# A change to a kernel

A Trainium2 kernel in Tile. Each change is traced through the code before it is run; then its result is given, and at the end why.

## The inputs

From the reference program:

~~~python
D_MODEL = 1024
BATCH = 1
SEQ = 256
DEPTH = 1
MEM_LEN = 256
MOBA_HEADS = 8
MOBA_HEAD_DIM = 64
MOBA_BLOCK = 256
MOBA_TOPK = 3
FOX_HEADS = 8
FOX_HEAD_DIM = 64
MEM_HEADS = 4
MEM_HEAD_DIM = 128
Q_BLOCK = 128
ROPE_THETA = 500000.0
ROPE_FRACTION_DIV = 4
N_BRANCHES = 3
D_FF = ((-((-8 * D_MODEL) // 3)) + 255) // 256 * 256
NORM_EPS = 1e-6
MOBA_WIDTH = MOBA_HEADS * MOBA_HEAD_DIM
FOX_WIDTH = FOX_HEADS * FOX_HEAD_DIM
MEM_WIDTH = MEM_HEADS * MEM_HEAD_DIM
IN_SIZES = (MOBA_WIDTH,) * 3 + (FOX_WIDTH,) * 3 + (FOX_HEADS, MEM_WIDTH) + (D_MODEL,) * N_BRANCHES
D_IN = sum(IN_SIZES)
DEPTH_2 = 2
N_MIXERS = 4
N_HEADS = 8
HEAD_DIM = D_MODEL // N_HEADS
ROPE_THETA_2 = 10000.0
HG_CHUNK = 64
DA_HALF = HEAD_DIM // 2
NSA_GROUPS = 2
NSA_HPG = N_HEADS // NSA_GROUPS
CMP_BLOCK = 32
CMP_STRIDE = 16
SLC_BLOCK = 64
SLC_TOPK = 16
WINDOW = 512
NSA_Q_BLOCK = 64
D_FF_2 = 2816
N_EXPERTS = 8
TOP_K = 2
D_FF_EXPERT = 3584
MOE_BLOCK = 128
LN_EPS = 1e-5
NEG = -1e30
FORCE = 1e9
def setup_inputs(seed=0):
    out = dict(first_inputs(seed))
    for name, value in second_inputs(seed + 1).items():
        if name != "x":
            out[name + "_2"] = value
    return out
def setup_inputs(seed=0):
    import zlib
    import numpy as np
    out = dict(_drawn_inputs(seed))
    spreads = {}
    factors = {'g_q_moba': 3.436,
     'g_k_moba': 3.294,
     'g_q_fox': 2.888,
     'g_k_fox': 3.195,
     'g_q_mem': 7.426,
     'g_k_mem': 5.38,
     'g_mem': 3.672,
     'hg_lb_2': 8.0,
     'hg_norm_g_2': 8.0,
     'da_norm_g_2': 8.0}
    for name, (base, spread) in spreads.items():
        noise = np.random.default_rng([zlib.crc32(name.encode()), seed]).standard_normal(out[name].shape)
        drawn = base * np.exp(spread * noise) if base else spread * noise
        out[name] = jnp.asarray(drawn.astype(out[name].dtype))
    for name, factor in factors.items():
        out[name] = (out[name] * factor).astype(out[name].dtype)
    return out
~~~

## The kernel

This version passes the check below. Parts that the changes do not touch are left out, as marked.

~~~python
import math
from contextlib import ExitStack
import numpy as np
import concourse.bass as bass
import concourse.tile as tile
from concourse import mybir
from concourse._compat import with_exitstack
F32 = mybir.dt.float32
F32R = mybir.dt.float32r
BF16 = mybir.dt.bfloat16
U32 = mybir.dt.uint32
I32 = mybir.dt.int32
AF = mybir.ActivationFunctionType
ALU = mybir.AluOpType
AX = mybir.AxisListType
PSUM = bass.MemoryType.PSUM
D = 1024
S = 256
KD = D // 128
DFF = 2816
NE = 8
DFE = 3584
NCH = DFE // 512
NEG = -1e30
RAW, HI, LO, LAG = 2, 4, 4, 2
PRIO, PIECES, PM = 400, 2, 2
QK, ROPE, AVD, AVH = 1, 0, 1, 2
LAM_INIT = 0.8 - 0.6 * math.exp(-0.3 * 1)
ALPHA = 4.0 ** 0.25
MS = {mybir.EngineType.Activation, mybir.EngineType.DVE}
LOGEXP = "natural_log_exp_and_others"
C_ID, C_ONES, C_MISC, C_KEEP = 0, 128, 256, 288
C_F1, C_COSM, C_SINM, C_CAUS, C_F1E = 288, 288, 304, 320, 448
C_HM, C_HME = 448, 768
C_DA, C_COSD, C_SIND, C_DAE = 768, 768, 832, 896
C_RT, C_STRI, C_IOTA, C_N = 896, 896, 1024, 1152
P_QM, P_KM, P_QF, P_KF, P_QC, P_KC, P_HN, P_DN, P_BF, P_LAM, P_LB, P_RG, P_N = 0, 1, 2, 3, 4, 5, 6, 7, 8, 9, 13, 37, 69
def constants():
    c = np.zeros((128, C_N), np.float32)
    p = np.arange(128)
    pos = np.arange(S, dtype=np.float32)
    c[p, C_ID + p] = 1.0
    c[:, C_ONES:C_ONES + 128] = 1.0
    inv_m = (1.0 / (np.float32(500000.0) ** (np.arange(8, dtype=np.float32) * np.float32(2.0) / np.float32(16)))).astype(np.float32)
    inv_d = (np.float32(10000.0) ** (-np.arange(32, dtype=np.float32) / np.float32(32))).astype(np.float32)
    ang_m = (pos[None, :] * inv_m[:, None]).astype(np.float32)
    ang_d = (pos[None, :] * inv_d[:, None]).astype(np.float32)
    for t in range(2):
        tk = slice(t * 128, t * 128 + 128)
        c[:, C_COSM + 8 * t:C_COSM + 8 * t + 8] = np.cos(ang_m[:, tk]).T
        c[:, C_SINM + 8 * t:C_SINM + 8 * t + 8] = np.sin(ang_m[:, tk]).T
        c[:, C_COSD + 32 * t:C_COSD + 32 * t + 32] = np.cos(ang_d[:, tk]).T
        c[:, C_SIND + 32 * t:C_SIND + 32 * t + 32] = np.sin(ang_d[:, tk]).T
    c[:, C_STRI:C_STRI + 128] = (p[:, None] < p[None, :])
    c[:, C_IOTA:C_IOTA + 128] = p[None, :]
    c[:, C_CAUS:C_CAUS + 128] = np.where(p[None, :] <= p[:, None], 0.0, NEG)
    for i, b in enumerate((32, 16, 8, 4, 2)):
# ... lines 58 to 68 stand in the diff
    return c
def params(i):
    t = np.zeros((128, P_N), np.float32)
    for col, name in ((P_QM, "g_q_moba"), (P_KM, "g_k_moba"), (P_QF, "g_q_fox"), (P_KF, "g_k_fox")):
        t[0:64, col] = i[name][0]
        t[64:128, col] = i[name][0]
    t[:, P_QC] = i["g_q_mem"][0]
# ... lines 76 to 83 stand in the diff
    t[:, P_RG + 16:P_RG + 32] = i["g_k_moba"][0][0:16]
    return t
def plan():
    out = []
    def cols8(w, c0, n):
        out.extend((w, None, 0, 8, c, 256) for c in range(c0, c0 + n, 256))
    def cols4(w, c0, n, rows=D):
        out.extend((w, None, k, 4, c, 512) for c in range(c0, c0 + n, 512) for k in range(0, rows, 512))
    def rows2(w, r0=0, n=D):
        out.extend((w, None, k, 2, 0, D) for k in range(r0, r0 + n, 256))
    def ffn(g, u, d):
        for f in range(0, DFF, 256):
            cols8(g, f, 256)
            cols8(u, f, 256)
            if f:
                rows2(d, f - 256, 256)
        rows2(d, DFF - 256, 256)
    cols4("w_mem_kv", 512, 512)
    cols4("w_mem_kv", 0, 512)
    cols4("w_in", 3080, 512)
    cols4("w_in", 0, 1024)
    cols4("w_in", 1024, 512)
    cols8("w_in", 5640, 1024)
    cols4("w_br_mem", 0, 1024, 512)
    cols4("w_in", 1536, 1024)
    cols4("w_in", 2560, 512)
    cols8("w_in", 3592, 1024)
    cols4("w_br_moba", 0, 1024, 512)
    cols8("w_in", 4616, 1024)
    cols4("w_br_fox", 0, 1024, 512)
    rows2("w_out")
    ffn("w_gate", "w_up", "w_down")
    cols4("hg_w_in_2", 0, 512)
    cols8("hg_w_in_2", 1024, 512)
    cols4("hg_w_in_2", 2048, 512)
    for c in (512, 1536):
        cols8("hg_w_in_2", c, 512)
    cols4("hg_w_in_2", 2560, 512)
    cols8("hg_w_in_2", 3072, 1024)
    rows2("hg_w_out_2")
    ffn("ffn_w_gate_2", "ffn_w_up_2", "ffn_w_down_2")
    for c in (0, 1024, 512, 1536, 2048, 2560):
        cols4("da_w_in_2", c, 512)
    rows2("da_w_out_2")
    first = len(out)
    for e in range(NE):
        for c in range(NCH + 1):
            if c < NCH:
                out.extend((w, e, k, 4, c * 512, 512) for w in ("moe_w_gate_2", "moe_w_up_2") for k in (0, 512))
            if c:
                out.extend(("moe_w_down_2", e, (c - 1) * 512, 4, n, 512) for n in (0, 512))
    return out, first
class Stream:
    def __init__(self, nc, src, kinds, raw, hi, lo):
        self.nc, self.src, self.kinds = nc, src, kinds
        self.rings = {"r": list(raw), "h": list(hi), "l": list(lo)}
        self.turn = {"r": 0, "h": 0, "l": 0}
        self.loaded, self.parts = {}, {}
        self.first = plan()[1]
        self.seek(0)
# ... lines 144 to 163 left out
    def _split(self):
# ... lines 165 to 168 left out
        for c in range(0, 2048, n):
            hc, lc, tc = (a[:, c:c + n] for a in (h, l, t))
            self.nc.scalar.activation(out=hc, in_=tc, func=AF.Copy)
            self.nc.vector.tensor_tensor(lc, tc, hc.bitcast(F32), op=ALU.subtract)
        self.parts[self.n_split] = (h, l)
# ... lines 174 to 177 left out
    def get(self, ahead=None):
        self.ahead(len(self.rings["h"]) if ahead is None else ahead + 1)
        k = self.kinds[self.n_use][3]
        h, l = self.parts.pop(self.n_use)
# ... lines 182 to 184 left out
def tile_kernel(ctx: ExitStack, tc: tile.TileContext, cst, par, wst, x, mem, g_mix, g_mem, g_ffn, w_forget,
                moe_w_router, ln_g, ln_b, out):
    nc = tc.nc
    V, A, T = nc.vector, nc.scalar, nc.tensor
# ... lines 189 to 198 left out
    def pa(name="pa"):
        return psA.tile([128, 512], F32, tag="A", name=name)
    def pb(name="pb"):
        return psB.tile([128, 512], F32, tag="B", name=name)
# ... lines 203 to 205 left out
    f1 = c1.enter_context(tc.tile_pool(name="f1", bufs=1))
    cs = const.tile([128, C_KEEP], F32, name="cs")
    pr = const.tile([128, P_N], F32, name="pr")
# ... lines 209 to 211 left out
    cf = f1.tile([128, C_F1E - C_F1], F32, name="cf")
    memt = f1.tile([128, 2, D], F32, tag="mg", name="memt")
    wf = f1.tile([128, KD, 8], F32, name="wf")
    def bcast(sp, row):
        t = sp.tile([128, D], F32, tag="gb", name="gb", bufs=2)
# ... lines 217 to 219 left out
        for c, row in enumerate((ln_g, ln_b)):
# ... lines 221 to 223 left out
    warm = f1.tile([128, 128], BF16, name="warm")
    V.memset(warm, 0.0)
    def busy(n):
        ps = pb("warm")
        for _ in range(n):
# ... lines 229 to 231 left out
    gb_mem = bcast(f1, g_mem)
    nc.sync.dma_start(out=cs, in_=cst[:, 0:C_KEEP])
    ident = cs[:, C_ID:C_ID + 128]
    ones = cs[:, C_ONES:C_ONES + 128]
    rot = cs[:, C_MISC + 18:C_MISC + 19]
    plain = cs[:, C_MISC + 19:C_MISC + 20]
# ... lines 238 to 240 left out
    def rstd_begin(ms, scale, eps):
        v, r = (sm.tile([128, 1], F32, tag=n, name=n, bufs=4) for n in ("nv", "nr"))
        V.tensor_scalar(out=v, in0=ms, scalar1=scale, scalar2=eps, op0=ALU.mult, op1=ALU.add)
        A.activation(out=r, in_=v, func=AF.Ln)
        A.activation(out=r, in_=r, func=AF.Exp, scale=-0.5)
        return v, r
    def rstd_end(v, r):
        w = sm.tile([128, 1], F32, tag="nw", name="nw", bufs=4)
        V.scalar_tensor_tensor(out=w, in0=v, scalar=r, in1=r, op0=ALU.mult, op1=ALU.mult)
        V.tensor_scalar(out=w, in0=w, scalar1=-0.5, scalar2=1.5, op0=ALU.mult, op1=ALU.add)
        V.tensor_tensor(w, w, r, op=ALU.mult)
        return w
    def inv_sqrt(m, eps, between):
        v, r, w = (mo.tile([128, 2], F32, name=n) for n in ("iv", "ir", "iw"))
        i = mo.tile([128, 2], I32, name="ii")
        V.tensor_scalar(out=v, in0=m, scalar1=eps, scalar2=None, op0=ALU.add)
        V.tensor_scalar(out=i, in0=v.bitcast(I32), scalar1=1, scalar2=None, op0=ALU.logical_shift_right)
        V.tensor_scalar(out=i, in0=i, scalar1=-1.0, scalar2=float(0x5f3759df), op0=ALU.mult, op1=ALU.add)
        r0 = i.bitcast(F32)
        for step in range(4):
# ... lines 261 to 265 left out
            V.scalar_tensor_tensor(out=r, in0=w, scalar=1.5, in1=r0, op0=ALU.add, op1=ALU.mult)
# ... lines 267 to 269 left out
    def evac_split(hi, lo, ps):
        A.activation(out=hi, in_=ps, func=AF.Copy)
        V.tensor_tensor(lo, ps, hi.bitcast(F32), op=ALU.subtract)
    def new_x():
        return (act.tile([128, KD, S], F32R, tag="xh", name="xh"), act.tile([128, KD, S], F32R, tag="xl", name="xl"))
    def to_fm(X, src, t, c, bank):
        ps = bank("tp").rearrange("p (k c) -> p k c", k=4)
        for k in range(4):
            T.transpose(ps[:, k], src[:, k * 128:k * 128 + 128], ident)
        r, tk = slice(4 * c, 4 * c + 4), slice(t * 128, t * 128 + 128)
        return lambda: evac_split(X[0][:, r, tk], X[1][:, r, tk], ps)
    def mm3(ps, pairs, first=True, last=True, late=1, mid=None):
        n = len(pairs)
        for i, ((ah, al), (bh, bl)) in enumerate(pairs):
            T.matmul(ps, ah, bh, start=first and i == 0, stop=False)
            if late:
                T.matmul(ps, al, bh, start=False, stop=False)
            else:
                T.matmul(ps, ah, bl, start=False, stop=False)
        if mid is not None:
            mid()
        for i, ((ah, al), (bh, bl)) in enumerate(pairs):
            if late:
                T.matmul(ps, ah, bl, start=False, stop=last and i == n - 1)
            else:
                T.matmul(ps, al, bh, start=False, stop=last and i == n - 1)
    def rms_t(X, src, gb, t, bank, n2):
        st = sm.tile([128, 1], F32, tag="rst", name="rst")
        n = n2[:, t]
        A.activation(out=n, in_=src[:, t], func=AF.Square, accum_out=st)
        st = rstd_end(*rstd_begin(st, 1.0 / D, 1e-6))
        for c in range(2):
            cc = slice(c * 512, c * 512 + 512)
            V.scalar_tensor_tensor(out=n[:, cc], in0=src[:, t, cc], scalar=st, in1=gb[:, cc], op0=ALU.mult,
                                   op1=ALU.mult)
        def turned():
            for c in range(2):
                to_fm(X, n[:, c * 512:c * 512 + 512], t, c, bank)()
# ... lines 308 to 327 left out
    def fm_unit(X, nk=8, cols=256):
        wh, wl = W.get()
        outs = []
        for c2 in range(0, cols, 256):
            ps = half(pa("fm"))
            for b in range(2):
                c = slice(c2 + b * 128, c2 + b * 128 + 128)
                mm3(ps[:, b], [((wh[:, k, c], wl[:, k, c]), (X[0][:, k], X[1][:, k])) for k in range(nk)],
# ... lines 336 to 340 left out
    def tok_cols(X, ahead=None):
        w = [W.get(ahead), W.get(ahead)]
        for t in range(2):
            tk = slice(t * 128, t * 128 + 128)
            ps = pa("tk")
            mm3(ps, [((X[0][:, k, tk], X[1][:, k, tk]), (w[k // 4][0][:, k % 4], w[k // 4][1][:, k % 4]))
                     for k in range(KD)], mid=tick)
            tick()
            yield t, ps
    def rows_acc(y, w, accs, t, first, last, cols=(0, 1)):
        tk = slice(t * 128, t * 128 + 128)
        for c in cols:
            cc = slice(c * 512, c * 512 + 512)
            mm3(accs[2 * t + c], [((y[0][:, k, tk], y[1][:, k, tk]), (w[0][:, k, cc], w[1][:, k, cc]))
# ... lines 355 to 357 left out
    def out_proj(Y, accs, after=None):
# ... lines 359 to 387 left out
    def ffn_begin(X, ff):
        U = (ff.tile([128, 2, S], F32R, tag="uh", name="uh"), ff.tile([128, 2, S], F32R, tag="ul", name="ul"))
        w = []
        def start(t):
# ... lines 392 to 394 left out
            ps = half(pa("gu"))
            for i in range(2):
                mm3(ps[:, i], [((X[0][:, k, tk], X[1][:, k, tk]), (w[i][0][:, k], w[i][1][:, k]))
                               for k in range(KD)])
            def rest():
                sg = ff.tile([128, 2, S], F32, tag="sg", name="sg")
                A.activation(out=sg[:, 0], in_=ps[:, 0], func=AF.Silu)
                V.tensor_tensor(sg[:, 0], sg[:, 0], ps[:, 1], op=ALU.mult)
                tp = pb("tp").rearrange("p (k c) -> p k c", k=4)
                for k in range(2):
                    T.transpose(tp[:, k], sg[:, 0, k * 128:k * 128 + 128], ident)
                evac_split(U[0][:, :, tk], U[1][:, :, tk], tp[:, 0:2])
            return rest
        return start, U
    def ffn(X, U, accs, ff):
        prev = U
        for f in range(256, DFF, 256):
            U = (ff.tile([128, 2, S], F32R, tag="uh", name="uh"), ff.tile([128, 2, S], F32R, tag="ul", name="ul"))
            (pg,) = fm_unit(X)
            sg = ff.tile([128, 2, S], F32, tag="sg", name="sg")
            last_silu = A.activation(out=sg, in_=pg, func=AF.Silu)
            (pu,) = fm_unit(X)
            V.tensor_tensor(sg, sg, pu, op=ALU.mult)
            evac_split(U[0], U[1], sg)
            if f < DFF - 256:
                w = W.get()
                for t in range(2):
                    rows_acc(prev, w, accs, t, f == 256, False)
                prev = U
        logexp_after(last_silu)
        w = [W.get(), W.get(2)]
        def tail(t):
            for c in range(2):
                for y, wd, e in ((prev, w[0], False), (U, w[1], True)):
                    rows_acc(y, wd, accs, t, False, e, (c,))
        return tail
    Xm, X = new_x(), new_x()
    vc = f1.tile([128, 2, 512], F32, name="v", tag="v", bufs=2)
    W.load(2)
    nc.sync.dma_start(out=memt[:, 1], in_=mem[128:256, :])
    nc.sync.dma_start(out=res[:, 0], in_=x[0:128, :])
    gb_mix = bcast(f1, g_mix)
    nc.sync.dma_start(out=res[:, 1], in_=x[128:256, :])
    W.load(4)
    nc.sync.dma_start(out=pr, in_=par)
    nc.sync.dma_start(out=cf, in_=cst[:, C_F1:C_F1E])
    nc.sync.dma_start(out=wf, in_=w_forget)
    n2 = f1.tile([128, 2, D], F32, tag="th", name="nrm", bufs=1)
    tok = tok_cols(Xm)
    for t in range(2):
        rms_t(Xm, memt, gb_mem, t, pa, n2)()
        if t == 0:
            busy(24)
        A.activation(out=vc[:, t], in_=next(tok)[1], func=AF.Copy)
    V.tensor_copy(identb, ident)
    V.tensor_copy(causb, cf[:, C_CAUS - C_F1:C_CAUS - C_F1 + 128])
    gq = f1.tile([128, 6], F32, name="gq")
    V.tensor_copy(gq, pr[:, 0:6])
    for c in (P_QM, P_KM):
        V.tensor_scalar(out=gq[:, c:c + 1], in0=gq[:, c:c + 1], scalar1=plain, scalar2=rot, op0=ALU.mult, op1=ALU.add)
    for c, f in ((P_QM, 0.125), (P_QF, 0.125), (P_QC, 128.0 ** -0.5)):
        V.tensor_scalar(out=gq[:, c:c + 1], in0=gq[:, c:c + 1], scalar1=f, scalar2=None, op0=ALU.mult)
    rc = f1.tile([128, 2, 2, 2, 8], F32, name="rc")
    rs = f1.tile([128, 2, 2, 2, 8], F32, name="rs")
    for j in range(2):
        g = pr[:, P_RG + 16 * j:P_RG + 16 * j + 16].rearrange("p (e i) -> p e i", e=2)
        for t in range(2):
            co, si = (cf[:, c - C_F1 + 8 * t:c - C_F1 + 8 * t + 8] for c in (C_COSM, C_SINM))
# ... lines 463 to 472 stand in the diff
        sq = sm.tile([128, 512], F32, tag="sq", name="sq", bufs=2)
        with urgent():
            A.activation(out=sq, in_=ps, func=AF.Square)
            m, r, w = (sm.tile([128, 8], F32, tag=f"q{i}", name=f"q{i}", bufs=2)[:, 0:H] for i in range(3))
            V.tensor_reduce(out=m, in_=vw(sq), axis=AX.X, op=ALU.add)
            V.tensor_scalar(out=m, in0=m, scalar1=1.0 / n, scalar2=eps, op0=ALU.mult, op1=ALU.add)
            if tables:
                A.activation(out=r, in_=m, func=AF.Ln)
                A.activation(out=r, in_=r, func=AF.Exp, scale=-0.5)
            else:
                i = r.bitcast(I32)
                V.tensor_scalar(out=i, in0=m.bitcast(I32), scalar1=1, scalar2=None, op0=ALU.logical_shift_right)
                V.tensor_scalar(out=i, in0=i, scalar1=-1.0, scalar2=float(0x5f3759df), op0=ALU.mult, op1=ALU.add)
            for _ in range(1 if tables else 3):
                V.tensor_tensor(w, r, r, op=ALU.mult)
                V.scalar_tensor_tensor(out=w, in0=w, scalar=-0.5, in1=m, op0=ALU.mult, op1=ALU.mult)
                V.scalar_tensor_tensor(out=r, in0=w, scalar=1.5, in1=r, op0=ALU.add, op1=ALU.mult)
            V.tensor_tensor(vw(sq), vw(ps), r[:, :, None].to_broadcast([128, H, n]), op=ALU.mult)
        return sq
    def turned4(src):
        tp = pb("tp").rearrange("p (k c) -> p k c", k=4)
        for k in range(4):
            T.transpose(tp[:, k], src[:, k * 128:k * 128 + 128], ident)
        return tp
    def qk_norm(X, gcol, n, between=None):
        dst = f1.tile([128, 4, S], F32, name="qk", tag="qk", bufs=4)
        for t, ps in tok_cols(X):
            d = row_norms(ps, n, 1e-6)
            if gcol in (P_QM, P_KM):
                j = gcol - P_QM
                x = d.rearrange("p (h d) -> p h d", h=8)[:, :, 0:16].rearrange("p h (e i) -> p h e i", e=2)
                a, b = (f1.tile([128, 8, 2, 8], F32, tag=f"ro{i}", name=f"ro{i}", bufs=1) for i in range(2))
                V.tensor_tensor(a, x, rc[:, j, t][:, None].to_broadcast([128, 8, 2, 8]), op=ALU.mult)
                for e in range(2):
                    V.tensor_tensor(b[:, :, e], x[:, :, 1 - e], rs[:, j, t, e][:, None].to_broadcast([128, 8, 8]),
                                    op=ALU.mult)
                V.tensor_tensor(x, a, b, op=ALU.add)
            def rest(t=t, d=d):
                A.activation(out=dst[:, :, t * 128:t * 128 + 128], in_=turned4(d), func=AF.Copy,
                             scale=gq[:, gcol:gcol + 1])
            later(rest, QK)
            if between is not None:
                between(t)
        return dst
    def val(X):
        v = f1.tile([128, 2, 512], F32, name="v", tag="v", bufs=2)
        for t, ps in tok_cols(X):
            A.activation(out=v[:, t], in_=ps, func=AF.Copy)
        return v
    def scores(sp, q, k, causal, bias=None, bufs=3, bank=None):
        n0 = 128 if causal else S
        ps = (bank or pb)("sc")[:, 0:n0 + S]
        P = sp.tile([128, 512], F32, name="P", tag="P", bufs=bufs)[:, 0:n0 + S]
        nmx = sm.tile([128, 2], F32, tag="nmx", name="nmx", bufs=4)
        sums = sm.tile([128, 2], F32, tag="sums", name="sums", bufs=4)
        for t, c in ((0, slice(0, n0)), (1, slice(n0, n0 + S))):
            nk = c.stop - c.start
            T.matmul(ps[:, c], q[:, t * 128:t * 128 + 128], k[:, 0:nk], start=True, stop=not causal and bias is None)
            if bias is not None:
                T.matmul(ps[:, c], bias[0][:, t * 128:t * 128 + 128], bias[1][:, 0:nk], start=False, stop=not causal)
            if causal:
                T.matmul(ps[:, c.stop - 128:c.stop], identb, causb, start=False, stop=True)
        with urgent():
            for t, c in ((0, slice(0, n0)), (1, slice(n0, n0 + S))):
                V.tensor_reduce(out=nmx[:, t:t + 1], in_=ps[:, c], axis=AX.X, op=ALU.max, negate=True)
                A.activation(out=P[:, c], in_=ps[:, c], func=AF.Exp, bias=nmx[:, t:t + 1], accum_out=sums[:, t:t + 1])
            V.reciprocal(out=sums, in_=sums)
        return P, sums
    def attention(Y, nh, dh, q, k, v, causal, bias=None):
        hb = 128 // dh
        n0 = 128 if causal else S
        halves = ((0, slice(0, n0)), (1, slice(n0, n0 + S)))
        P, pt, yp = {}, {}, None
        def begin(h):
            P[h], rs = scores(f1, q(h), k(h), causal, bias(h) if bias is not None else None, bufs=3, bank=pa)
            for t, c in halves:
                V.tensor_scalar(out=P[h][:, c], in0=P[h][:, c], scalar1=rs[:, t:t + 1], scalar2=None, op0=ALU.mult)
        def turn(h):
            p = P.pop(h)
            pT = pb("pT").rearrange("p (c t) -> p c t", c=4)
            T.transpose(pT[:, 0], p[:, 0:128], ident)
            T.transpose(pT[:, 1], p[:, n0:n0 + 128], ident)
            T.transpose(pT[:, 2], p[:, n0 + 128:n0 + 256], ident)
            if not causal:
                T.transpose(pT[:, 3], p[:, 128:256], ident)
            pt[h] = f1.tile([128, 4, 128], F32, tag="pt", name="pt", bufs=2)
            n = 3 if causal else 4
            A.activation(out=pt[h][:, 0:n], in_=pT[:, 0:n], func=AF.Copy)
        def weigh(h, yp):
            r = h % (2 * hb)
            o = yp[(h % hb) * dh:(h % hb) * dh + dh, r // hb]
            hv = slice(h * dh, h * dh + dh)
            p = pt.pop(h)
            T.matmul(o, v[:, 0, hv], p[:, 0:2], start=True, stop=False)
            T.matmul(o[:, 128:256], v[:, 1, hv], p[:, 2], start=False, stop=causal)
            if not causal:
                T.matmul(o[:, 0:128], v[:, 1, hv], p[:, 3], start=False, stop=True)
            if r == 2 * hb - 1:
                b2 = h // hb - 1
                evac_split(Y[0][:, b2:b2 + 2], Y[1][:, b2:b2 + 2], yp)
        def step(i):
            nonlocal yp
            h = i - LAG - 1
            if h >= 0:
                if h % (2 * hb) == 0:
                    yp = half(pb("yp"))
                weigh(h, yp)
            if 0 <= i - LAG < nh:
                turn(i - LAG)
            if i < nh:
                begin(i)
        beside.extend(lambda i=i: step(i) for i in range(nh + LAG + 1))
    def pair(t):
        return lambda h: t[64 * (h % 2):64 * (h % 2) + 64, h // 2]
    n2 = f1.tile([128, 2, D], F32, tag="th", name="nrm", bufs=1)
    turned = [rms_t(X, res, gb_mix, t, pa, n2) for t in range(2)]
    kc = qk_norm(Xm, P_KC, 128, lambda t: turned[t]())
    qc = qk_norm(X, P_QC, 128)
    yc = new_x()
    attention(yc, 4, 128, lambda h: qc[:, h], lambda h: kc[:, h], vc, False)
    qm = qk_norm(X, P_QM, 64)
# ... lines 594 to 600 stand in the diff
        th = f1.tile([128, KD, S], F32, name="th", tag="th", bufs=1)
        for u in range(4):
            (ps,) = fm_unit(X)
            A.activation(out=th[:, 2 * u:2 * u + 2], in_=ps, func=AF.Copy)
        logexp_after(A.activation(out=th, in_=th, func=AF.Sigmoid))
        for u in range(2):
            for j, ps in enumerate(fm_unit(Y, nk=4, cols=512)):
                sl = slice(4 * u + 2 * j, 4 * u + 2 * j + 2)
                if first:
                    V.tensor_tensor(mg[:, sl], th[:, sl], ps, op=ALU.mult)
                else:
                    V.tensor_tensor(th[:, sl], th[:, sl], ps, op=ALU.mult)
                    V.tensor_tensor(mg[:, sl], mg[:, sl], th[:, sl], op=ALU.add)
# ... lines 614 to 638 stand in the diff
    finished()
    yf = new_x()
    attention(yf, 8, 64, pair(qf), pair(kf), vf, True, fox_bias)
    branch(ym)
    finished()
    branch(yf)
    Y = new_x()
    for u in range(4):
        y = blocks2(Y, u)
        evac_split(y[0], y[1], mg[:, 2 * u:2 * u + 2])
    c1.close()
    c2 = ctx.enter_context(ExitStack())
    ff = c2.enter_context(tc.tile_pool(name="f2", bufs=2, reuse_waits="tile"))
    gb_ffn = bcast(ff, g_ffn)
    n2 = ff.tile([128, 2, D], F32, name="nrm", bufs=1)
    accs = [pb("acc") for _ in range(4)]
    tail = out_proj(Y, accs)
    X = new_x()
    start, U = ffn_begin(X, ff)
    def add_res(accs, t, c):
        cc = slice(c * 512, c * 512 + 512)
        V.tensor_tensor(res[:, t, cc], accs[2 * t + c], res[:, t, cc], op=ALU.add)
        return res[:, t, cc]
    def finish(t):
        for c in range(2):
            add_res(accs, t, c)
        rms_t(X, res, gb_ffn, t, pa, n2)()
    joined(tail, finish, start)
    wr = mo.tile([128, KD, 8], F32, name="wrt")
    nc.sync.dma_start(out=wr, in_=moe_w_router)
    ct = mo.tile([128, C_N - C_RT], F32, name="ct")
    nc.sync.dma_start(out=ct, in_=cst[:, C_RT:C_N])
    stri = ct[:, C_STRI - C_RT:C_STRI - C_RT + 128]
    iota = ct[:, C_IOTA - C_RT:C_IOTA - C_RT + 128]
    iota8 = cs[:, C_MISC + 20:C_MISC + 28]
    R = mo.tile([128, KD, 16], F32R, name="wrh")
    evac_split(R[:, :, 0:8], R[:, :, 8:16], wr)
    acc2 = [pb("acc") for _ in range(4)]
# ... lines 677 to 684 stand in the diff
        cols = [slice(c * 512, c * 512 + 512) for c in range(2)]
        for c, cc in enumerate(cols):
            V.scalar_tensor_tensor(out=res[:, t, cc], in0=res[:, t, cc], scalar=ALPHA, in1=accs[2 * t + c],
                                   op0=ALU.mult, op1=ALU.add)
            V.bn_stats(out=st[:, c], in_=res[:, t, cc])
        V.bn_aggr(out=mv, in_=st)
        v, r = rstd_begin(mv[:, 1:2], 1.0, 1e-5)
        for cc in cols:
            V.scalar_tensor_tensor(out=res[:, t, cc], in0=res[:, t, cc], scalar=mv[:, 0:1], in1=gb[:, cc],
                                   op0=ALU.subtract, op1=ALU.mult)
        r = rstd_end(v, r)
        place = []
        for c, cc in enumerate(cols):
            V.scalar_tensor_tensor(out=res[:, t, cc], in0=res[:, t, cc], scalar=r, in1=bb[:, cc], op0=ALU.mult,
                                   op1=ALU.add)
            place.append(to_fm(X, res[:, t, cc], t, c, bank))
        for p in place:
            p()
    def val8(v, X, c, ahead=None):
        tok = tok_cols(X, ahead)
        def start(t):
            ps = next(tok)[1]
            return lambda: A.activation(out=v[:, t, c * 512:c * 512 + 512], in_=ps, func=AF.Copy)
        return start
    ch = ctx.enter_context(ExitStack())
    hp = q0 = start = None
    def open_hp():
        nonlocal hp, q0, start
        c2.close()
        hp = ch.enter_context(tc.tile_pool(name="hp", bufs=1, reuse_waits="tile"))
        q0 = hp.tile([128, 4, S], F32, name="hq", tag="hq", bufs=2)
        tok = tok_cols(X2, 0)
        def start(t):
            ps = next(tok)[1]
            def rest():
                g = sm.tile([128, 512], F32, name="qs", tag="sq", bufs=2)
                A.activation(out=g, in_=ps, func=AF.Sigmoid)
                V.tensor_tensor(g, g, ps, op=ALU.mult)
                later(lambda: A.activation(out=q0[:, :, t * 128:t * 128 + 128], in_=turned4(g), func=AF.Copy), 0)
            return rest
    joined(tail, finish, lambda t: start(t), open_hp)
    v = hp.tile([128, 2, D], F32, name="v8")
    X = X2
    hc = hp.tile([128, C_HME - C_HM], F32, name="hcs")
    nc.sync.dma_start(out=hc, in_=cst[:, C_HM:C_HME])
    lbr = pr[:, P_LB:P_LB + 24].rearrange("p (r h) -> p r h", r=3)
    le = hp.tile([128, 3, 8], F32, name="le")
    lb = hp.tile([128, 8], F32, name="lb")
    om = hp.tile([128, 8], F32, name="om")
    V.tensor_tensor(lb, lbr[:, 0], lbr[:, 1], op=ALU.max)
    V.tensor_tensor(lb, lb, lbr[:, 2], op=ALU.max)
    V.tensor_tensor(le, lbr, lb[:, None, :].to_broadcast([128, 3, 8]), op=ALU.subtract)
    A.activation(out=le, in_=le, func=AF.Exp)
    V.tensor_tensor(lb, le[:, 0], le[:, 1], op=ALU.add)
    V.tensor_tensor(lb, lb, le[:, 2], op=ALU.add)
    V.reciprocal(out=lb, in_=lb)
    V.tensor_tensor(lb, lb, le[:, 0], op=ALU.mult)
    V.tensor_scalar(out=om, in0=lb, scalar1=-1.0, scalar2=1.0, op0=ALU.mult, op1=ALU.add)
    gh = pr[:, P_HN:P_HN + 1]
    def query_forget(hf, begun=None):
        k, F = (hp.tile([128, 4, S], F32, name=n, tag=n, bufs=2) for n in ("hk", "hf"))
        q = begun or hp.tile([128, 4, S], F32, name="hq", tag="hq", bufs=2)
# ... lines 747 to 750 left out
        for u in range(2):
            (ps,) = fm_unit(X)
            A.activation(out=F[:, 2 * u:2 * u + 2], in_=ps, func=AF.Sigmoid)
            for b in range(2):
                h = 4 * hf + 2 * u + b
                V.tensor_scalar(out=F[:, 2 * u + b], in0=F[:, 2 * u + b], scalar1=om[:, h:h + 1],
                                scalar2=lb[:, h:h + 1], op0=ALU.mult, op1=ALU.add)
        V.tensor_scalar(out=k, in0=F, scalar1=-1.0, scalar2=1.0, op0=ALU.mult, op1=ALU.add)
        return q, k, F
    def decayed_scores(sc, q, k, F):
# ... lines 761 to 765 left out
        for st in range(2):
            ps = pb("lv").rearrange("p (h t) -> p h t", h=4)
            product(ps, st, q[:, :, st * 128:st * 128 + 128])
            V.tensor_tensor(sq[:, 4 * st:4 * st + 4], ps, ident[:, None, :].to_broadcast([128, 4, 128]), op=ALU.mult)
        yield
        Q = hp.tile([128, 4, S], F32, name="hQ", tag="hQ", bufs=2)
        V.tensor_tensor(Q, q, F, op=ALU.mult)
        dec, b, i = F, 1, 4
        while 2 * b < S:
            ps = pb("lv").rearrange("p (h t) -> p h t", h=8)
# ... lines 776 to 778 left out
            if 2 * b >= 64:
                for r in range(0, 128, 2 * b):
                    A.activation(out=sq[r:r + b, :, r + b:r + 2 * b], in_=ps[r:r + b, :, r // 2:r // 2 + b], func=AF.Copy)
            else:
                mk = hc[:, 64 * i:64 * i + 64].bitcast(U32).rearrange("p (n b) -> p n b", b=b)
                V.copy_predicated(out=sq.rearrange("p h (n e b) -> p h n e b", e=2, b=b)[:, :, :, 1],
                                  mask=mk[:, None].to_broadcast([128, 8, 64 // b, b]),
                                  data=ps.rearrange("p h (n b) -> p h n b", b=b))
            n = 4 * S // (2 * b)
            vw = lambda t: t.rearrange("p h (n e b) -> p (h n) e b", e=2, b=b)
            dv = dec.rearrange("p h (n e) -> p (h n) e", e=2)
            V.tensor_tensor(vw(Q)[:, :, 1], vw(Q)[:, :, 1], dv[:, :, 0:1].to_broadcast([128, n, b]), op=ALU.mult)
            V.tensor_tensor(vw(k)[:, :, 0], vw(k)[:, :, 0], dv[:, :, 1:2].to_broadcast([128, n, b]), op=ALU.mult)
            nd = hp.tile([128, 4, S // (2 * b)], F32, name="nd", tag=f"nd{b}", bufs=1)
# ... lines 793 to 795 left out
        ps = pb("lv").rearrange("p (h t) -> p h t", h=4)
        product(ps, 0, Q[:, :, 128:256])
        A.activation(out=cross, in_=ps, func=AF.Copy)
        sc.append((sq, cross))
    gate = hp.tile([128, KD, S], F32, name="gate")
    Y = new_x()
    sc = []
    def weighed(u):
        sq, cross = sc[u // 2]
        ps = pb("ov")
# ... lines 806 to 813 left out
        def rest():
# ... lines 815 to 817 left out
            evac_split(y[0], y[1], g)
# ... lines 819 to 835 left out
    acc3 = [pa("acc") for _ in range(4)]
    c3 = ctx.enter_context(ExitStack())
    wln = wx = ff = gb = bb = None
    def open_ffn(u):
        nonlocal wln, wx, ff, gb, bb
        if u == 1:
# ... lines 842 to 845 left out
            ff = c3.enter_context(tc.tile_pool(name="f3", bufs=2, reuse_waits="tile"))
            gb, bb = bcast2(ff.tile([128, 2 * D], F32, name="gb", bufs=1), 0, 0)
# ... lines 848 to 850 left out
    joined(tail, lambda t: ln_t(X3, acc3, gb, bb, pb, t), start)
    W.grow("r", [wx] * 3)
    gb2, bb2 = bcast2(wln.tile([128, 2048], F32, tag="wr", name="gb", bufs=1), 0, 1)
    acc4 = [pb("acc") for _ in range(4)]
# ... lines 855 to 859 left out
    def roped(scale, ahead=None):
        d = da.tile([128, 4, S], F32, name="dq", tag="dq", bufs=3)
        tok = tok_cols(X4, ahead)
        def start(t):
            ps = next(tok)[1]
            def rest():
# ... lines 866 to 869 left out
                with urgent():
                    V.tensor_tensor(vw(a), vw(ps), co[:, None, None].to_broadcast([128, 8, 2, 32]), op=ALU.mult)
                    V.scalar_tensor_tensor(out=vw(b)[:, :, 0], in0=vw(ps)[:, :, 1], scalar=-1.0,
                                           in1=si[:, None].to_broadcast([128, 8, 32]), op0=ALU.mult, op1=ALU.mult)
                    V.tensor_tensor(vw(b)[:, :, 1], vw(ps)[:, :, 0], si[:, None].to_broadcast([128, 8, 32]),
                                    op=ALU.mult)
                    V.tensor_tensor(a, a, b, op=ALU.add)
                later(lambda: A.activation(out=d[:, :, t * 128:t * 128 + 128], in_=turned4(a), func=AF.Copy,
# ... lines 878 to 888 left out
    joined(tail, lambda t: ln_t(X4, acc4, gb2, bb2, pa, t), lambda t: first[0](t), open_da)
    X = X4
    gb, bb = bcast2(wln.tile([128, 2048], F32, tag="wr", name="gb", bufs=1), 1, 0)
# ... lines 892 to 896 left out
    for j in range(2):
        V.tensor_tensor(lam[:, j:j + 1], pr[0:64, P_LAM + 2 * j:P_LAM + 2 * j + 1],
                        pr[0:64, P_LAM + 2 * j + 1:P_LAM + 2 * j + 2], op=ALU.mult)
    lp = pb("lp")[:, 0:2]
    T.matmul(lp, cs[0:64, C_ONES:C_ONES + 128], lam, start=True, stop=True)
    le2 = da.tile([128, 2], F32, name="le2")
    A.activation(out=le2, in_=lp, func=AF.Exp)
    V.tensor_tensor(nl, le2[:, 1:2], le2[:, 0:1], op=ALU.subtract)
    V.tensor_scalar(out=nl, in0=nl, scalar1=-LAM_INIT, scalar2=None, op0=ALU.add)
    V.tensor_scalar(out=gd, in0=pr[:, P_DN:P_DN + 1], scalar1=1.0 - LAM_INIT, scalar2=None, op0=ALU.mult)
    Y = new_x()
    P, qk = {}, []
    def av(u):
        ps = pb("ov")
# ... lines 911 to 918 left out
        def rest():
            y = blocks2(Y, u)
            yp = turned4(d).rearrange("p (b t) c -> p b (t c)", b=2)
            A.activation(out=y[0], in_=yp, func=AF.Copy, scale=gd)
            V.scalar_tensor_tensor(out=y[1], in0=yp, scalar=gd, in1=y[0].bitcast(F32), op0=ALU.mult,
                                   op1=ALU.subtract)
            ready.append(u)
        later(rest, AVD, False)
    def begin(h):
        q, k = qk[h // 4]
        b = h % 4
        P0, r0 = scores(da, q[0:64, b], k[0:64, b], True, bufs=4, bank=pa)
        P1, r1 = scores(da, q[64:128, b], k[64:128, b], True, bufs=4, bank=pb)
        with urgent():
            V.tensor_scalar(out=r1, in0=r1, scalar1=nl, scalar2=None, op0=ALU.mult)
            for t, c in ((0, slice(0, 128)), (1, slice(128, 384))):
                V.tensor_scalar(out=P1[:, c], in0=P1[:, c], scalar1=r1[:, t:t + 1], scalar2=None, op0=ALU.mult)
                V.scalar_tensor_tensor(out=P0[:, c], in0=P0[:, c], scalar=r0[:, t:t + 1], in1=P1[:, c],
                                       op0=ALU.mult, op1=ALU.add)
        P[h] = P0
    def turn(h):
        p = P.pop(h)
        pT = pb("pT")[:, 0:384].rearrange("p (c t) -> p c t", c=3)
        for j in range(3):
            T.transpose(pT[:, j], p[:, j * 128:j * 128 + 128], ident)
        A.activation(out=AT[:, h].rearrange("p (c t) -> p c t", c=3), in_=pT, func=AF.Copy)
# ... lines 945 to 965 left out
    acc5 = [pa("acc") for _ in range(4)]
# ... lines 967 to 980 left out
    def logits(t):
        tk = slice(t * 128, t * 128 + 128)
        lp = pb("lgp")
        for k in range(KD):
            T.matmul(lp[:, 0:16], X5[0][:, k, tk], R[:, k], start=k == 0, stop=False)
            T.matmul(lp[:, 0:8], X5[1][:, k, tk], R[:, k, 0:8], start=False, stop=k == KD - 1)
        return lp
    def route(t, lp):
        V.tensor_copy(lg[:, t], lp[:, 0:8])
        V.tensor_tensor(lg[:, t], lg[:, t], lp[:, 8:16], op=ALU.add)
        V.max(out=m8[:, t], in_=lg[:, t])
        V.max_index(out=i8[:, t], in_max=m8[:, t], in_values=lg[:, t])
        V.tensor_copy(fi[:, t], i8[:, t, 0:2])
        V.tensor_scalar(out=M0[:, t], in0=iota8, scalar1=fi[:, t, 0:1], scalar2=None, op0=ALU.is_equal)
        V.scalar_tensor_tensor(out=M[:, t], in0=iota8, scalar=fi[:, t, 1:2], in1=M0[:, t], op0=ALU.is_equal,
                               op1=ALU.add)
    def ranks():
        rp = pb("rkp")[:, 0:16].rearrange("p (t e) -> p t e", t=2)
# ... lines 999 to 1001 left out
        V.scalar_tensor_tensor(out=rk, in0=rp, scalar=1.0, in1=M, op0=ALU.add, op1=ALU.mult)
        V.tensor_scalar(out=rk, in0=rk, scalar1=-1.0, scalar2=None, op0=ALU.add)
    def dense(t, w):
        tk = slice(t * 128, t * 128 + 128)
        ps = pa("gu")
        mm3(ps, [((X5[0][:, k, tk], X5[1][:, k, tk]), (w[k // 4][0][:, k % 4], w[k // 4][1][:, k % 4]))
                 for k in range(KD)])
# ... lines 1009 to 1011 left out
        A.activation(out=sg, in_=ps, func=AF.Silu)
        return sg
    def slots(e, base):
        Pm = mp.tile([128, 2, 128], F32, name="Pm", tag="Pm", bufs=1)
        r = rk[:, :, e]
        if base:
            r = mp.tile([128, 2], F32, name="rb", tag="rb", bufs=1)
            V.tensor_scalar(out=r, in0=rk[:, :, e], scalar1=float(-base), scalar2=None, op0=ALU.add)
# ... lines 1020 to 1022 left out
    def gather(Pm):
        x2 = act.tile([128, 2, KD, 128], F32R, name="xe", tag="xh")
        xe = (x2[:, 0], x2[:, 1])
        for k4 in range(0, KD, 4):
            ps = pb("gx").rearrange("p (k c) -> p k c", k=4)
# ... lines 1028 to 1031 left out
            evac_split(xe[0][:, k4:k4 + 4], xe[1][:, k4:k4 + 4], ps)
        return xe
    def back(Pm, e):
        pT = pb("pT").rearrange("p (c t) -> p c t", c=4)
# ... lines 1036 to 1042 left out
        A.activation(out=PT, in_=pT[:, 0:2], func=AF.Copy)
# ... lines 1044 to 1050 left out
    def gates():
        for t in range(2):
            V.tensor_tensor(gt[:, t, 1:2], m8[:, t, 1:2], m8[:, t, 0:1], op=ALU.subtract)
            A.activation(out=gt[:, t, 1:2], in_=gt[:, t, 1:2], func=AF.Exp)
            V.tensor_scalar(out=gt[:, t, 0:1], in0=gt[:, t, 1:2], scalar1=1.0, scalar2=None, op0=ALU.add)
            V.reciprocal(out=gt[:, t, 0:1], in_=gt[:, t, 0:1])
            V.tensor_tensor(gt[:, t, 1:2], gt[:, t, 1:2], gt[:, t, 0:1], op=ALU.mult)
            V.tensor_tensor(G[:, t], M[:, t], M0[:, t], op=ALU.subtract)
            V.tensor_scalar(out=G[:, t], in0=G[:, t], scalar1=gt[:, t, 1:2], scalar2=None, op0=ALU.mult)
            V.scalar_tensor_tensor(out=G[:, t], in0=M0[:, t], scalar=gt[:, t, 0:1], in1=G[:, t], op0=ALU.mult,
                                   op1=ALU.add)
        cp = pb("cp")[:, 0:8]
        for t in range(2):
            T.matmul(cp, ones, M[:, t], start=t == 0, stop=t == 1)
        V.tensor_reduce(out=cmax, in_=cp, axis=AX.X, op=ALU.max)
        V.tensor_copy(cint, cmax)
        V.tensor_scalar(out=macc, in0=res, scalar1=ALPHA, scalar2=None, op0=ALU.mult)
    def expert(sl, e, nxt, late, begun=None):
        Pm, xe = sl
        accs = ret = prev = turn = None
        def features(turn, U=None):
            U = U or (sm.tile([128, 4, 128], F32R, name="uh", tag="r2", bufs=1),
                 mp.tile([128, 4, 128], F32R, name="ul", tag="ul", bufs=1))
            pT = pb("uT").rearrange("p (c t) -> p c t", c=4)
# ... lines 1075 to 1080 left out
            evac_split(U[0], U[1], pT)
# ... lines 1082 to 1084 left out
        def scaled(n):
            cc = slice(n * 512, n * 512 + 512)
            if nxt is None:
                exact[n] = sm.tile([128, 512], F32, name="ye", tag="sq", bufs=2)
                A.activation(out=exact[n], in_=accs[n], func=AF.Copy, scale=gs)
                return
            A.activation(out=y[0][:, cc], in_=accs[n], func=AF.Copy, scale=gs)
            V.scalar_tensor_tensor(out=y[1][:, cc], in0=accs[n], scalar=gs, in1=y[0][:, cc].bitcast(F32),
                                   op0=ALU.mult, op1=ALU.subtract)
        def scattered(n):
            cc = slice(n * 512, n * 512 + 512)
            for t in range(2):
                ps = pb("sp")
# ... lines 1098 to 1102 left out
                V.tensor_tensor(macc[:, t, cc], macc[:, t, cc], ps, op=ALU.add)
                if nxt is None:
                    V.bn_stats(out=fst[:, t, n], in_=macc[:, t, cc])
        for c in range(NCH + 1):
# ... lines 1107 to 1109 left out
            elif c < NCH:
                for g in range(2):
                    ps = pa("gu")
                    for u in range(2):
                        w = W.get(behind)
                        mm3(ps, [((xe[0][:, 4 * u + k], xe[1][:, 4 * u + k]), (w[0][:, k], w[1][:, k]))
# ... lines 1116 to 1131 left out
            if c == 0:
                if late is not None:
                    late()
                accs = [pb("dn") for _ in range(2)]
# ... lines 1136 to 1141 left out
            if c:
                for n in range(2):
                    w = W.get(behind)
                    mm3(accs[n], [((prev[0][:, k], prev[1][:, k]), (w[0][:, k], w[1][:, k])) for k in range(4)],
# ... lines 1146 to 1169 left out
    with tc.manual_schedule(engines=MS):
        tail(0)
        ln_t(X5, acc5, gb, bb, pb, 0)
# ... lines 1173 to 1178 left out
        ln_t(X5, acc5, gb, bb, pb, 1)
# ... lines 1180 to 1187 left out
        V.tensor_tensor(s0, s0, u0, op=ALU.mult)
# ... lines 1189 to 1192 left out
        V.tensor_tensor(s1, s1, u1, op=ALU.mult)
        experts((Pm, xe), 0, [s0, s1])
        gbf, bbf = bcast2(wln.tile([128, 2048], F32, tag="wr", name="gb", bufs=1), 1, 1)
    most = nc.values_load(cint[0:1, 0:1], min_val=0, max_val=S)
# ... lines 1197 to 1201 left out
        V.bn_aggr(out=mv[:, t], in_=fst[:, t])
    def centred(t, c):
        cc = slice(c * 512, c * 512 + 512)
        return lambda: V.scalar_tensor_tensor(out=macc[:, t, cc], in0=macc[:, t, cc], scalar=mv[:, t, 0:1],
                                              in1=gbf[:, cc], op0=ALU.subtract, op1=ALU.mult)
    with tc.manual_schedule(engines=MS):
        r = inv_sqrt(mv[:, :, 1], 1e-5, [centred(t, c) for t in range(2) for c in range(2)])
        for t in range(2):
            for c in range(2):
                cc = slice(c * 512, c * 512 + 512)
                V.scalar_tensor_tensor(out=macc[:, t, cc], in0=macc[:, t, cc], scalar=r[:, t:t + 1], in1=bbf[:, cc],
                                       op0=ALU.mult, op1=ALU.add)
                nc.sync.dma_start(out=out[t * 128:t * 128 + 128, cc], in_=macc[:, t, cc])
def arrange(inputs):
    i = {k: np.asarray(v) for k, v in inputs.items()}
    kinds, _ = plan()
    wst = np.empty((len(kinds), 128, 2048), np.float32)
# ... lines 1219 to 1222 left out
    def rows(w):
        return np.ascontiguousarray(w.reshape(KD, 128, -1).transpose(1, 0, 2))
# ... lines 1225 to 1227 left out
    return {f"in_{k}_dram": np.ascontiguousarray(v) for k, v in a.items()}
def kernel(**inputs):
# ... lines 1230 to 1235 left out
    args.append(nc.dram_tensor("out_0_dram", (S, D), F32, kind="ExternalOutput").ap())
# ... lines 1237 to 1239 left out
    return r.results[0]["out_0_dram"].reshape(1, S, D)
~~~

## The check

Each version is built for the chip and then run in the instruction-level simulator with its race detector on. The run must end, and the outputs must be finite and agree with the reference within bounds. A version can fail by a data race, a semaphore race, a deadlock, NaN or inf, wrong values, a read of memory that it has not written, or a refusal by the build. The simulator fills memory that was never written with NaN and refuses most reads of bytes that still belong to an earlier tile. Tile gives a tile its slot at its first write; tiles of one tag take their slots in the order in which the code first writes them, while other ready work may be reordered; a deadlock over slots is found when the kernel is built. The race detector takes semaphore waits and drains, with what follows from them, as order. Queue order serves between TensorE's matmuls and transposes, except in the row-tile case below; on another engine it does not order a compute instruction's write after an earlier compute instruction's read, whatever the distance. It also counts as data races, when nothing orders them, two engines on one PSUM bank and 32-partition quadrant, reads included; two matmuls from different row tiles of one tiling mode into one bank and quadrant; and two Pool instructions in which different Q7 cores both read or both write the same 16 partitions, the cores being counted from each operand's start partition. A wait on an engine's compute instruction covers its earlier compute instructions. Most reads of SBUF or PSUM bytes last written under another tensor's name are refused, padding included.

## Change 1, to the kernel above

~~~diff
--- before.py
+++ after.py
@@ -58,11 +58,12 @@
         t = p[p % b >= b // 2]
         c[:, C_HM + 64 * i:C_HM + 64 * (i + 1)] = (p[:, None] // b == t[None, :] // b) & (p[:, None] % b < b // 2)
     m = C_MISC
-    c[8:16, m] = 1.0
-    c[0:8, m + 1] = -1.0
-    for h in range(8):
-        c[h, m + 2 + h] = 1.0
-        c[8 + h, m + 10 + h] = 1.0
+    for r in (0, 64):
+        c[r + 8:r + 16, m] = 1.0
+        c[r:r + 8, m + 1] = -1.0
+        for h in range(8):
+            c[r + h, m + 2 + h] = 1.0
+            c[r + 8 + h, m + 10 + h] = 1.0
     c[:, m + 18] = p % 64 < 16
     c[:, m + 19] = p % 64 >= 16
     c[:, m + 20:m + 28] = np.arange(8)[None, :]
@@ -76,8 +77,7 @@
     t[:, P_KC] = i["g_k_mem"][0]
     t[:, P_HN] = i["hg_norm_g_2"]
     t[:, P_DN] = i["da_norm_g_2"]
-    t[0:8, P_BF] = i["b_forget"][0]
-    t[8:16, P_BF] = i["b_forget"][0]
+    t[0:80, P_BF] = np.tile(i["b_forget"][0], 10)
     t[0:64, P_LAM:P_LAM + 4] = i["da_lam_2"].T
     t[:, P_LB:P_LB + 24] = i["hg_lb_2"].reshape(3, 8, 128).transpose(2, 0, 1).reshape(128, 24)
     t[:, P_RG:P_RG + 16] = i["g_q_moba"][0][0:16]
@@ -463,10 +463,9 @@
             V.tensor_tensor(rc[:, j, t], g, co[:, None, :].to_broadcast([128, 2, 8]), op=ALU.mult)
             V.scalar_tensor_tensor(out=rs[:, j, t, 0], in0=g[:, 1], scalar=-1.0, in1=si, op0=ALU.mult, op1=ALU.mult)
             V.tensor_tensor(rs[:, j, t, 1], g[:, 0], si, op=ALU.mult)
-    wfh = f1.tile([128, KD, 16], F32R, name="wfh")
-    wfl = f1.tile([128, KD, 16], F32R, name="wfl")
-    for j in range(2):
-        evac_split(wfh[:, :, 8 * j:8 * j + 8], wfl[:, :, 8 * j:8 * j + 8], wf)
+    wfh = f1.tile([128, KD, 10, 8], F32R, name="wfh")
+    wfl = f1.tile([128, KD, 10, 8], F32R, name="wfl")
+    evac_split(wfh, wfl, wf[:, :, None].to_broadcast([128, KD, 10, 8]))
     def row_norms(ps, n, eps, tables=True):
         H = 512 // n
         vw = lambda a: a.rearrange("p (h d) -> p h d", h=H)
@@ -594,7 +593,7 @@
     km = qk_norm(X, P_KM, 64)
     vm = val(X)
     finished()
-    ym = f1.tile([128, 4, S], F32R, name="yh"), f1.tile([128, 4, S], F32R, name="yl")
+    ym = tuple(f1.tile([128, 4, S], F32R, name="ym", tag="gb", bufs=2) for _ in range(2))
     attention(ym, 8, 64, pair(qm), pair(km), vm, True)
     mg = f1.tile([128, KD, S], F32, name="mg", tag="mg")
     def branch(Y, first=False):
@@ -614,25 +613,29 @@
     branch(yc, True)
     qf = qk_norm(X, P_QF, 64)
     kf = qk_norm(X, P_KF, 64)
-    fp = pb("fp")[0:16, 0:S]
-    mm3(fp, [((wfh[:, k], wfl[:, k]), (X[0][:, k], X[1][:, k])) for k in range(KD)])
-    fx = f1.tile([16, S], F32, name="fx")
-    fa = f1.tile([16, S], F32, name="fa")
-    cum = f1.tile([16, S], F32, name="cum")
-    V.tensor_scalar(out=fx, in0=fp, scalar1=pr[0:16, P_BF:P_BF + 1], scalar2=None, op0=ALU.add)
+    fp = pb("fp")[0:80, 0:S]
+    mm3(fp, [((wfh[:, k].rearrange("p a b -> p (a b)"), wfl[:, k].rearrange("p a b -> p (a b)")), (X[0][:, k], X[1][:, k]))
+             for k in range(KD)])
+    fx = f1.tile([80, S], F32, name="fx")
+    fa = f1.tile([80, S], F32, name="fa")
+    cum = f1.tile([80, S], F32, name="cum")
+    V.tensor_scalar(out=fx, in0=fp, scalar1=pr[0:80, P_BF:P_BF + 1], scalar2=None, op0=ALU.add)
     A.activation(out=fa, in_=fx, func=AF.Abs)
     A.activation(out=fa, in_=fa, func=AF.Exp, scale=-1.0)
     A.activation(out=fa, in_=fa, func=AF.Ln, bias=1.0)
     V.scalar_tensor_tensor(out=fx, in0=fx, scalar=0.0, in1=fa, op0=ALU.min, op1=ALU.subtract)
-    V.tensor_tensor_scan(out=cum, data0=cs[0:16, C_ONES:C_ONES + 1].to_broadcast([16, S]), data1=fx, initial=0.0,
+    V.tensor_tensor_scan(out=cum, data0=cs[0:80, C_ONES:C_ONES + 1].to_broadcast([80, S]), data1=fx, initial=0.0,
                          op0=ALU.mult, op1=ALU.add)
+    parts = f1.tile([80, S], F32R, name="parts")
+    A.activation(out=parts, in_=cum, func=AF.Copy)
+    V.tensor_tensor(parts[64:80], cum[64:80], parts[64:80].bitcast(F32), op=ALU.subtract)
     def fox_bias(h):
         m = C_MISC
-        fq = f1.tile([16, S], F32, name="fq", tag="fq", bufs=1)
-        fk = f1.tile([16, S], F32, name="fk", tag="fk", bufs=1)
-        V.tensor_scalar(out=fq, in0=cum, scalar1=cs[0:16, m:m + 1], scalar2=cs[0:16, m + 2 + h:m + 3 + h],
+        fq = f1.tile([80, S], F32R, name="fq", tag="fq", bufs=1)
+        fk = f1.tile([80, S], F32R, name="fk", tag="fk", bufs=1)
+        V.tensor_scalar(out=fq, in0=parts.bitcast(F32), scalar1=cs[0:80, m:m + 1], scalar2=cs[0:80, m + 2 + h:m + 3 + h],
                         op0=ALU.mult, op1=ALU.add)
-        V.tensor_scalar(out=fk, in0=cum, scalar1=cs[0:16, m + 1:m + 2], scalar2=cs[0:16, m + 10 + h:m + 11 + h],
+        V.tensor_scalar(out=fk, in0=parts.bitcast(F32), scalar1=cs[0:80, m + 1:m + 2], scalar2=cs[0:80, m + 10 + h:m + 11 + h],
                         op0=ALU.mult, op1=ALU.add)
         return fq, fk
     vf = val(X)
@@ -677,8 +680,9 @@
     tail = ffn(X, U, acc2, ff)
     X2 = new_x()
     def finish(t):
-        for c in range(2):
-            to_fm(X2, add_res(acc2, t, c), t, c, pa)()
+        place = [to_fm(X2, add_res(acc2, t, c), t, c, pa) for c in range(2)]
+        for p in place:
+            p()
     def ln_t(X, accs, gb, bb, bank, t):
         st = sm.tile([128, 2, 6], F32, tag="bst", name="bst")
         mv = sm.tile([128, 2], F32, tag="bmv", name="bmv")
~~~

### Trace

1. Hunks in order.
- `constants()`: the selector rows 0..15 of columns `m`..`m+17` are repeated at rows 64..79.
- `params()`: `P_BF` is filled on rows 0..79 with the eight biases tiled ten times.
- `wfh`/`wfl`: `[128, KD, 16]` becomes `[128, KD, 10, 8]`; one `evac_split` over a broadcast `wf` replaces two.
- `ym`: two tiles named `yh`/`yl` become two tiles of tag `gb`, `bufs=2`, in `f1`.
- Fox gate: `fp`, `fx`, `fa` and `cum` grow from 16 to 80 partitions. A new F32R `parts` is added, and `fq`/`fk` become `[80, S]` F32R.
- `finish` before `open_hp`: both `to_fm` calls run before either evacuation, so two `pa` banks are held.

2. Constants. For `r = 64`, `c[72:80, m] = 1`, `c[64:72, m+1] = -1`, `c[64+h, m+2+h] = 1` and `c[72+h, m+10+h] = 1`. The last column written is `m+17`, so `m+18` (`rot`) is not disturbed. All lie below `C_KEEP = 288`, so the `cs` DMA brings them in. Rows 16..63 of these columns stay zero from `np.zeros`, as no other printed writer touches 256..273. `np.tile(b, 10)` has 80 entries, row p holding bias p % 8. This matches a weight layout in which column 8a+b is head b.

3. The weight split. `wf[:, :, None].to_broadcast([128, KD, 10, 8])` has steps 8, 0, 1 over 8, 10, 8. Is that too many dimensions for `V.tensor_tensor(lo, ps, hi.bitcast(F32), ...)`? The Trainium skill's page on DVE scalar operands gives this layout three 3-D patterns, and the SBUF page carries the partition count separately as `num_active_channels`. The three free dims therefore fit. `hi` and `lo` are contiguous. Both inputs are SBUF at partition 0, so no quadrant mismatch arises. `wf` is filled by `nc.sync.dma_start(out=wf, in_=w_forget)`, in full. The element count is 640 on each side.

4. The `fp` matmuls. `wfh[:, k]` is `[128, 10, 8]` with steps 8, 1, which `rearrange("p a b -> p (a b)")` merges into 80 contiguous columns. The stationary operand is `[128, 80]`, the moving one `[128, 256]`, both F32R, and the output is `fp[0:80, 0:256]`. That is 1 KiB in one bank, starting at partition 0. `mm3` opens with `start` on k = 0 alone and ends with `stop` on the last late product. M = 80 touches three quadrants, and the first matmul clears them. Rows 80..95 are never read. The group is sound.

5. The gate chain. `fx` reads `fp` with `pr[0:80, P_BF]`; all 80 rows have bias and data. `fa` and `fx` follow on 80 rows. The scan multiplies by `cs[0:80, C_ONES]`, which is one on every row, and adds `fx`. So `cum[p]` is head p % 8 for every p < 80, all finite. Rows 16..63 hold extra copies, relevant because they later meet a zero factor: 0 × finite is 0, with no NaN.

6. `parts`. `A.activation(out=parts, in_=cum, func=AF.Copy)` writes 80 rows as F32R. Then rows 64..79 become `cum - parts`, in place. Is the in-place write hazardous? Input 1 and output have the same addresses and steps, so each element is read before its own write. Both SBUF inputs start at partition 64, the same quadrant, so the VectorE hang rule for mismatched quadrants is not met. ACT before DVE is a tracked dependency on one tile. Rows 64 + p carry heads (64 + p) % 8 = p % 8, so the remainder is the one belonging to rows 0..15.

7. `fox_bias`, head h = 0: `fq = parts * cs[m] + cs[m+2]`. Row 0 gives 1, rows 8..15 give the high part, row 64 gives 1, rows 72..79 the low part, and the rest are 0. `fk = parts * cs[m+1] + cs[m+10]`: rows 0..7 give minus the high part, row 8 gives 1, rows 64..71 minus the low part, row 72 gives 1. The product sums row 0: −hi_k; row 8: +hi_q; row 64: −lo_k; row 72: +lo_q. Rows 1..7 pair `fq = 0` and rows 9..15 pair `fk = 0`. The result is cum_q − cum_k for head 0. For h = 3 the rows are 3, 11, 67, 75; for h = 7 they are 7, 15, 71, 79, the last row inside 80. Wrong values are excluded: the high value and 1.0 are already F32R values, and only the small remainder is rounded.

8. The bias matmul in `scores`: `bias[0][:, t*128:...]` against `bias[1][:, 0:nk]`, both F32R, K = 80, from partition 0, with nk = 128 then 256. Both operands were written as F32R by VectorE. It continues a group opened by an F32 matmul with K = 64 starting at partition 0 or 64. Could this be two row tiles of one mode in one bank? The contraction of 80 rows crosses partition 64, so it cannot be a 64-row tile; the q·k matmul is a 64-row tile. They are not different row tiles of one mode, and the 80-row span is not a disjoint sibling tile at 64. The flags are unchanged: `stop=not causal` on the bias, and the `identb` matmul stops the group.

9. `fq`/`fk` rotation: `bufs=1`, so head h+1's write waits for both bias matmuls of head h. These need only a `pa` bank and operands already written. In `begin(h)` the bias is produced before `scores` takes its bank, so no cycle closes.

10. `ym` in tag `gb`. Size: 4·256·4 = 4096 B, equal to `[128, D]` F32 = 4096 B. The earlier tag users in `f1` are `gb_mem` and `gb_mix`; `gb_ffn` comes from `ff`. `gb_mem` is last read in the first `rms_t` loop, and `gb_mix` in `turned = [rms_t(X, res, gb_mix, ...)]`, whose multiplications run at the call and not in the deferred part. Both precede the first `evac_split` of `ym`, so releases need nothing later. First writes run high then low, giving `ym[0]`, `ym[1]`. Are all bytes written before `branch(ym)`? With hb = 2, h = 3 gives b2 = 0 and h = 7 gives b2 = 2, covering 0..3. `finished()` stands before `branch(ym)`. Its body is left out, but its call place is unchanged.

11. Space in `f1`: `wfh` and `wfl` add 2048 B each, `parts` adds 1024 B, and the two `y` tiles give back 8192 B. The pool shrinks by 3072 B per partition. No refusal for space follows.

12. `finish`. For each c, `add_res` writes `res[:, t, cc]`, then `to_fm` takes a `pa` bank and transposes; afterwards two evacuations run. The accumulators `acc2` are on `pb`, so they do not compete. `psA` provides at least four banks, because `acc5 = [pa("acc") for _ in range(4)]` holds four at once. Could two held banks wait on `X2`'s slot? If `X2` reuses an earlier activation slot, its readers are issued earlier on TensorE, so they need nothing behind these transposes. The closure keeps its own `ps`, `r` and `tk`, so c = 0 and c = 1 do not mix. The same `res` columns are not rewritten between transpose and evacuation. The body of `joined` is left out, but each `finish(t)` returns with both banks evacuated.

13. Weighing: no fault was found on any schedule. The riskiest new access is the F32R bias contraction over 80 rows, including the 48 filler rows. It is closed by the zero selector rows 16..63, the finite `cum` there and the full write `A.activation(out=parts, in_=cum, ...)`. A residual doubt is a builder rule about F32R operands or the broadcast pattern. The forecast is that the version passes.

Verdict before the run: it passes the check (chance of passing: 86 in 100).

### Result

The version passed the check.

## Why change 1 passed

A near version failed with a data race:

~~~text
PsumBankConflict: PSUM bank conflict (core 0): PE WRITE(sc_1998) and the earlier PE WRITE(sc_1998) both use PSUM bank 3, partitions 0-31, and nothing orders them: the earlier instruction is PE instruction #1173 and engine PE is only synchronized with PE instructions through #1148. PSUM collision: two Tensor Engine matmuls from different row tiles (stationary operands at SBUF partitions 64 and 0, tiling mode 64x128) write the same PSUM bank quadrant (partitions 0-127 and 0-127) without ordering. The PE array runs different row tiles of one tiling mode concurrently; on trn2 this is NRT error 1004 (PSUM_COLLISION) at 4 or more fp32 columns per matmul and silently wrong sums at 1-2 columns.
[cut]
~~~

From that version to this one (the hunks that bear on the fault; 3 others are left out):

~~~diff
--- before.py
+++ after.py
@@ -59,5 +59,5 @@
         c[:, C_HM + 64 * i:C_HM + 64 * (i + 1)] = (p[:, None] // b == t[None, :] // b) & (p[:, None] % b < b // 2)
     m = C_MISC
-    for r in (0, 32):
+    for r in (0, 64):
         c[r + 8:r + 16, m] = 1.0
         c[r:r + 8, m + 1] = -1.0
@@ -615,26 +614,27 @@
     qf = qk_norm(X, P_QF, 64)
     kf = qk_norm(X, P_KF, 64)
-    fp = pb("fp")[0:48, 0:S]
-    mm3(fp, [((wfh[:, k], wfl[:, k]), (X[0][:, k], X[1][:, k])) for k in range(KD)])
-    fx = f1.tile([48, S], F32, name="fx")
-    fa = f1.tile([48, S], F32, name="fa")
-    cum = f1.tile([48, S], F32, name="cum")
-    V.tensor_scalar(out=fx, in0=fp, scalar1=pr[0:48, P_BF:P_BF + 1], scalar2=None, op0=ALU.add)
+    fp = pb("fp")[0:80, 0:S]
+    mm3(fp, [((wfh[:, k].rearrange("p a b -> p (a b)"), wfl[:, k].rearrange("p a b -> p (a b)")), (X[0][:, k], X[1][:, k]))
+             for k in range(KD)])
+    fx = f1.tile([80, S], F32, name="fx")
+    fa = f1.tile([80, S], F32, name="fa")
+    cum = f1.tile([80, S], F32, name="cum")
+    V.tensor_scalar(out=fx, in0=fp, scalar1=pr[0:80, P_BF:P_BF + 1], scalar2=None, op0=ALU.add)
     A.activation(out=fa, in_=fx, func=AF.Abs)
     A.activation(out=fa, in_=fa, func=AF.Exp, scale=-1.0)
     A.activation(out=fa, in_=fa, func=AF.Ln, bias=1.0)
     V.scalar_tensor_tensor(out=fx, in0=fx, scalar=0.0, in1=fa, op0=ALU.min, op1=ALU.subtract)
-    V.tensor_tensor_scan(out=cum, data0=cs[0:48, C_ONES:C_ONES + 1].to_broadcast([48, S]), data1=fx, initial=0.0,
+    V.tensor_tensor_scan(out=cum, data0=cs[0:80, C_ONES:C_ONES + 1].to_broadcast([80, S]), data1=fx, initial=0.0,
                          op0=ALU.mult, op1=ALU.add)
-    parts = f1.tile([48, S], F32R, name="parts")
+    parts = f1.tile([80, S], F32R, name="parts")
     A.activation(out=parts, in_=cum, func=AF.Copy)
-    V.tensor_tensor(parts[32:48], cum[32:48], parts[32:48].bitcast(F32), op=ALU.subtract)
+    V.tensor_tensor(parts[64:80], cum[64:80], parts[64:80].bitcast(F32), op=ALU.subtract)
     def fox_bias(h):
         m = C_MISC
-        fq = f1.tile([48, S], F32R, name="fq", tag="fq", bufs=1)
-        fk = f1.tile([48, S], F32R, name="fk", tag="fk", bufs=1)
-        V.tensor_scalar(out=fq, in0=parts.bitcast(F32), scalar1=cs[0:48, m:m + 1], scalar2=cs[0:48, m + 2 + h:m + 3 + h],
+        fq = f1.tile([80, S], F32R, name="fq", tag="fq", bufs=1)
+        fk = f1.tile([80, S], F32R, name="fk", tag="fk", bufs=1)
+        V.tensor_scalar(out=fq, in0=parts.bitcast(F32), scalar1=cs[0:80, m:m + 1], scalar2=cs[0:80, m + 2 + h:m + 3 + h],
                         op0=ALU.mult, op1=ALU.add)
-        V.tensor_scalar(out=fk, in0=parts.bitcast(F32), scalar1=cs[0:48, m + 1:m + 2], scalar2=cs[0:48, m + 10 + h:m + 11 + h],
+        V.tensor_scalar(out=fk, in0=parts.bitcast(F32), scalar1=cs[0:80, m + 1:m + 2], scalar2=cs[0:80, m + 10 + h:m + 11 + h],
                         op0=ALU.mult, op1=ALU.add)
         return fq, fk
~~~

The place where it could most easily have broken is the score bank of an odd head. `pair` takes `t[64 * (h % 2):64 * (h % 2) + 64, h // 2]`, so for odd h the q·k matmul contracts over partitions 64 to 127, and the bias matmul adds to the same `ps[:, c]` straight after.

`fq = f1.tile([80, S], F32R, ...)`, with `fk` alike, keeps this right. Eighty rows from partition 0 cross partition 64 and cannot be a 64-row tile, so the pair is not two row tiles of one tiling mode.

The near version had `f1.tile([48, S], F32R, ...)`. Forty-eight rows fit the 64-row tile at partition 0. Its message says so: `sc_1998` was written twice, "stationary operands at SBUF partitions 64 and 0, tiling mode 64x128", with nothing ordering the two. The head is not named; an odd head is likely, since only those start at 64.

The deciding rule is in the check text, the message and the Trainium skill's PSUM page: queue order does not serve across row tiles of one mode that write one bank and quadrant. The starting kernel's 16 rows were likely a 32-row tile, another mode. Moving the remainder from 32 to 64 (`for r in (0, 64):`) is what makes the contraction 80 rows high.

The trace in hindsight. The forecast was right. Step 8 decided it: 64-row q·k at partition 0 or 64, against an 80-row bias that "crosses partition 64", so no sibling row tile. Recounted: 8·80·4 − 8·16·4 = 2048 B for each of `wfh` and `wfl`, 1024 B for `parts`, 8192 B returned, net 3072 B less; `b2` is 0 at h = 3 and 2 at h = 7. Step 13 ranks the 48 filler rows beside the contraction as the risk, though the row-tile question of step 8 was the sharper one. Step 12 rested on left-out `joined` and an unseen slot count for `X2`. The result settles, for build and simulator, the open doubts about F32R operands, the broadcast pattern and the two held `pa` banks; a chip run is not run.

To carry over. When a change alters the row count or start partition of a matmul that adds into a bank and quadrant another matmul has just written, work out the row tile and tiling mode of both: with the same column size in the mode and nothing ordering the two, 48 rows at 0 beside 64 rows at 64 collide, 80 rows at 0 do not.
